# A change to a kernel

A Trainium2 kernel in raw Bass. Each change is traced through the code before it is run; then its result is given, and at the end why.

## The inputs

From the reference program:

~~~python
D_MODEL = 1024
BATCH = 1
SEQ = 1024
DEPTH = 1
ATT_HEADS = 16
ATT_HEAD_DIM = 64
KV_LATENT = 128
IDX_HEADS = 8
IDX_DIM = 64
TOPK_MAX = 256
Q_BLOCK = 128
REL_BUCKETS = 32
REL_MAX_DIST = 128
SSM_INNER = 2 * D_MODEL
SSM_HEAD_DIM = 64
SSM_HEADS = SSM_INNER // SSM_HEAD_DIM
SSM_GROUPS = 4
SSM_HEADS_PER_GROUP = SSM_HEADS // SSM_GROUPS
SSM_STATE = 128
SSM_CONV = 4
SSM_CHUNK = 128
SSM_XBC = SSM_INNER + 2 * SSM_GROUPS * SSM_STATE
FFN_DIM = 2816
FFN_CONV = 3
EPS = 1e-6
IN_SPLITS = (
    ATT_HEADS * ATT_HEAD_DIM,
    KV_LATENT,
    IDX_HEADS * IDX_DIM,
    IDX_DIM,
    IDX_HEADS,
    SSM_INNER,
    SSM_XBC,
    SSM_HEADS,
    D_MODEL,
    D_MODEL,
)
IN_COLS = sum(IN_SPLITS)
MEM_TOKENS = 256
ROPE_THETA = 10000.0
RMS_EPS = 1e-6
NEG_INF = -1e30
MLA_HEADS = 8
Q_LORA = 256
KV_LORA = 128
MLA_NOPE = 64
MLA_ROPE = 32
MLA_QK = MLA_NOPE + MLA_ROPE
MLA_V = 64
MLA_W = MLA_HEADS * MLA_V
DIFF_HEADS = 4
DIFF_D = 32
DIFF_V = 2 * DIFF_D
MEM_HEADS = 4
def setup_inputs(seed=0):
    out = dict(first_inputs(seed))
    for name, value in second_inputs(seed + 1).items():
        if name != "x":
            out[name + "_2"] = value
    return out
def setup_inputs(seed=0):
    import zlib
    import numpy as np
    out = dict(_drawn_inputs(seed))
    spreads = {}
    factors = {'kv_norm': 5.002,
     'conv_ssm_b': 6.474,
     'conv_ffn_b': 7.479,
     'norm_g_2': 8.0,
     'mla_q_norm_g_2': 8.0,
     'mla_kv_norm_g_2': 8.0,
     'mla_qn_g_2': 8.0,
     'mla_kn_g_2': 8.0,
     'diff_qn_g_2': 8.0,
     'diff_kn_g_2': 8.0,
     'diff_lambda_2': 3.97,
     'diff_subln_g_2': 8.0,
     'mem_norm_g_2': 8.0,
     'mem_qn_g_2': 8.0,
     'mem_kn_g_2': 8.0}
    for name, (base, spread) in spreads.items():
        noise = np.random.default_rng([zlib.crc32(name.encode()), seed]).standard_normal(out[name].shape)
        drawn = base * np.exp(spread * noise) if base else spread * noise
        out[name] = __import__('jax').numpy.asarray(drawn.astype(out[name].dtype))
    for name, factor in factors.items():
        out[name] = (out[name] * factor).astype(out[name].dtype)
    return out
~~~

## The kernel

This version passes the check below. Parts that the changes do not touch are left out, as marked.

~~~python
import math
from contextlib import ExitStack
import numpy as np
import concourse.bass as bass
from concourse import mybir
F32 = mybir.dt.float32
BF16 = mybir.dt.bfloat16
I32 = mybir.dt.int32
F32R = mybir.dt.float32r
ALU = mybir.AluOpType
ACT = mybir.ActivationFunctionType
AX = mybir.AxisListType
P = 128
S = 1024
D = 1024
TT = S // P
KT = D // P
EPS = 1e-6
HEADS, HD = 16, 64
# ... lines 20 to 22 left out
INNER = 2048
SSMH = 32
GROUPS = 4
HPG = SSMH // GROUPS
CONV = 4
FFN = 2816
FT = FFN // P
XT = (INNER + 2 * GROUPS * 128) // P
O_Q, O_C, O_QI, O_KI, O_WI, O_Z, O_X, O_DT, O_GA, O_GS = (
# ... lines 32 to 34 left out
MLAH, NOPE, ROPE, MQK = 8, 64, 32, 96
DH, DD = 8, 32
# ... lines 37 to 41 left out
Kf = 1024
# ... lines 43 to 52 left out
def hybrid_two_blocks(nc, t):
    ctx = ExitStack()
    with ctx:
        def sb(name, shape, dt=F32):
            return ctx.enter_context(nc.sbuf_tensor(name, shape, dt))
        def sem(name):
            return ctx.enter_context(nc.semaphore(name))
# ... lines 60 to 62 left out
        def rounded(off):
            if off not in rounded_tiles:
                rounded_tiles[off] = nc.alloc_sbuf_tensor_at(f"rounded{off}", [P, Kf], F32R,
                                                             offset=arena_at + int(off * Kf) * 4)
            return rounded_tiles[off][:, :]
        def at(off, *shape):
            o, n = int(off * Kf), int(np.prod(shape))
            v = arena[:, o:o + n]
            if len(shape) == 2:
                v = v.rearrange("p (a b) -> p a b", b=shape[1])
            if len(shape) == 3:
                v = v.rearrange("p (a b c) -> p a b c", b=shape[1], c=shape[2])
            return v
        ident = sb("ident", [P, P])
        tri = sb("tri", [P, P])
        after = sb("after", [P, P])
# ... lines 79 to 82 left out
        cols = sb("cols", [P, 4, P])
# ... lines 84 to 108 left out
        def dram(name, shape):
            return nc.dram_tensor(name, shape, F32, kind="Internal").ap()
# ... lines 111 to 116 stand in the diff
        psum = ctx.enter_context(nc.psum_tensor("psum", [P, 8, 512], F32))
# ... lines 118 to 122 left out
        tile_of, before = {}, {}
        def bank(name, n=1):
            b = turn[0] if turn[0] + n <= 8 else 0
            turn[0] = (b + n) % 8
            before[name] = owner[b:b + n]
            used[b] += 1
            owner[b:b + n] = [(b, used[b])] * n
            tile_of[name] = (b, used[b], n)
            return psum_of(name)
        def psum_of(name):
            b, _, n = tile_of[name]
            return psum[:, b, :] if n == 1 else psum[:, b:b + n, :].rearrange("p a b -> p (a b)")
        def full(name):
            return filled[tile_of[name][0]]
        def completed(name):
            return filled[tile_of[name][0]], tile_of[name][1]
        def empty(name):
            return evacuated[tile_of[name][0]]
        def written(name):
            return evacuated[tile_of[name][0]], tile_of[name][1] + 1
        def vacated(name, k=0):
            b, count = before[name][k]
            return evacuated[b], count + 1
# ... lines 146 to 151 left out
        spent_by = {}
        def weight(name, pieces, gate=0, split=False):
# ... lines 154 to 166 left out
        def loaded(name):
            i, count = weights[name]
            return wslot_in[i], count
        def weight_at(name, n):
            base = arena[:, (41 + weights[name][0]) * Kf:(42 + weights[name][0]) * Kf]
            return base[:, 0:(Kf // n) * n].rearrange("p (a b) -> p a b", b=n)
        def split(name):
# ... lines 174 to 180 stand in the diff
        w_in2 = kp(t["w_in_2"][0])
        def w_cols(name, w, k0, kn, lo, n, gate=0, split=False):
            weight(name, [(kn, n, 0, n, w[:, k0:k0 + kn, lo:lo + n])], gate, split)
        def w_wide(name, w, kn, lo, n, gate=0, split=False):
            for k in range(0, kn, 2):
                w_cols((name, k), w, k, 2, lo, n, gate, split)
# ... lines 187 to 189 left out
        w_cols("c", w_in, 0, 8, O_C, LAT)
        weight("small", [(8, 40, 0, 8, w_in[:, :, O_WI:O_WI + 8]), (8, 40, 8, 40, w_in[:, :, O_DT:O_DT + 32])])
# ... lines 192 to 212 stand in the diff
            w_cols(("up", j, 1), w_up, 0, 8, FFN + P * j, P, split=True)
# ... lines 214 to 218 left out
        for c, (lo, n) in enumerate(IN2):
# ... lines 220 to 227 left out
        squared = sem("squared")
# ... lines 229 to 232 left out
        relu_used = sem("relu_used")
        exp_ready = sem("exp_ready")
        out_ready = sem("out_ready")
        phase_done = sem("phase_done")
        z_out = [sem(f"z_out{i}") for i in range(4)]
        hT_out = sem("hT_out")
# ... lines 239 to 247 stand in the diff
        step_made = sem("step_made")
# ... lines 249 to 252 left out
        gated = sem("gated")
# ... lines 254 to 261 stand in the diff
        high_made = sem("high_made")
        parts_made = sem("parts_made")
        mem_in = sem("mem_in")
# ... lines 265 to 271 stand in the diff
        w_small_in = sem("w_small_in")
# ... lines 273 to 278 left out
        hT = at(0, KT, S)
        x_tok = at(8, TT, D)
        hs = at(16, 2, D)
        qT = at(8, KT, S)
        attT = qT
# ... lines 284 to 297 left out
        bias_row = at(38.75, 384 // 2 * 2)
# ... lines 299 to 314 stand in the diff
        zc = [at(10 + 2 * n, INNER) for n in range(2)]
# ... lines 316 to 318 left out
        btok = [at(43 + 0.5 * n, 512) for n in range(2)]
# ... lines 320 to 330 stand in the diff
        actT = at(16, FT, S)
        act_parts = [[[rounded(off + n) for n in range(2)] for off in offs]
# ... lines 333 to 353 left out
        squared_n = {}
# ... lines 355 to 379 left out
        sq_order = ([("x", i) for i in range(TT)] + [("ssd", c) for c in range(TT)] + [("h2", i) for i in range(TT)]
                    + [("mem", i) for i in range(2)])
# ... lines 382 to 388 stand in the diff
        def parts(name):
            return parts_made, part_order.index(name) + 1
        def down_step(c, k):
            return c * (FT - 1) + k + 1
# ... lines 393 to 443 left out
        def _(pe):
            def mm(out, lhsT, rhs, start=True, stop=True):
                return pe.matmul(out, lhsT, rhs, start=start, stop=stop)
# ... lines 447 to 455 left out
            def stationary_weights(name, wnames, xT, both=False):
# ... lines 457 to 462 left out
                for half in range(2):
# ... lines 464 to 475 left out
                    if not both:
                        last.then_inc(full((*name, half)), 1)
# ... lines 478 to 489 stand in the diff
                pe.wait_ge(*vacated(name))
                pe.wait_ge(*vacated(name, 1))
                n = 0
                for wn in wnames:
# ... lines 494 to 507 stand in the diff
                ws = [weight_at((name, k), n) for k in range(0, kn, 2)]
                for tt in range(TT):
                    out = bank((*name, tt))
                    pe.wait_ge(*vacated((*name, tt)))
                    for k in range(kn):
                        last = mm(out[:, 0:n], xT[:, k, tt * P:(tt + 1) * P], ws[k // 2][:, k % 2, :],
# ... lines 514 to 520 stand in the diff
                for s in range(n + 4):
                    if s < n:
                        u = units[s]
                        out = bank(("S", base + s), 1 if u["nk"] <= 4 else 2)
                        pe.wait_ge(*vacated(("S", base + s)))
# ... lines 526 to 563 left out
            def norm_tiles(key, src, n0, tiles, before=None):
                for tt in tiles:
                    pe.wait_ge(scaled, n0 + tt + 1)
                    for half in range(2):
                        four((key, tt, half), [src[:, tt % 2, (4 * half + n) * P:(4 * half + n + 1) * P] for n in range(4)])
# ... lines 569 to 578 left out
            for tt in range(TT):
                out = bank(("c", tt))
                pe.wait_ge(*vacated(("c", tt)))
                for k in range(KT):
                    mm(out[:, 0:LAT], hT[:, k, tt * P:(tt + 1) * P], wc[:, k, :], k == 0, k == KT - 1)
# ... lines 584 to 590 stand in the diff
                pe.wait_ge(*written(("qi", j, 1)))
# ... lines 592 to 603 left out
            for wn, key in (("w_uk", "ukT"), ("w_uv", "uvT")):
                pe.wait_ge(*loaded(wn))
# ... lines 606 to 616 stand in the diff
                for half in range(2):
                    out = bank(("kT", j, half))
                    pe.wait_ge(*vacated(("kT", j, half)))
                    mm(out, ukT[:, j * P:(j + 1) * P], ckvT[:, half * 512:half * 512 + 512]).then_inc(full(("kT", j, half)), 1)
# ... lines 621 to 629 left out
            def att_transposed(i):
                pe.wait_ge(*written(("O", HEADS * i + HEADS - 1)))
                for half in range(2):
                    four(("aT", i, half), [att[:, 0, (4 * half + n) * P:(4 * half + n + 1) * P] for n in range(4)])
            attend(units1, 0, att_transposed)
# ... lines 635 to 641 stand in the diff
                here = slice(c * P, (c + 1) * P)
# ... lines 643 to 675 left out
            for n in range(NG + 4):
# ... lines 677 to 689 left out
                if n >= 4 and (n - 4) % GROUPS == 3:
                    cc = (n - 4) // GROUPS
                    pe.wait_ge(ynorm, cc + 1)
                    for q in range(4):
# ... lines 694 to 725 stand in the diff
# ... lines 726 to 732 left out
            def memory():
# ... lines 734 to 740 left out
                for tt in range(2):
                    out = bank(("mem", tt))
                    pe.wait_ge(*vacated(("mem", tt)))
                    for k in range(KT):
# ... lines 745 to 751 stand in the diff
                outs = [bank(("dn", c, tt)) for tt in range(TT)]
                for tt in range(TT):
                    pe.wait_ge(*vacated(("dn", c, tt)))
                for k in range(FT):
# ... lines 756 to 759 left out
                    pe.wait_ge(*parts(("act", c, k)))
                    for tt in range(TT):
                        here = slice(tt * P, (tt + 1) * P)
                        last = three(outs[tt], ah[:, here], al[:, here], wh[:, k % 2, :], wl[:, k % 2, :],
                                     k == 0, k == FT - 1)
# ... lines 765 to 775 stand in the diff
            for tt in range(TT):
                for half in range(2):
                    pe.wait_ge(*written(("h3", tt, half)))
# ... lines 779 to 831 left out
        def _(sp):
# ... lines 833 to 848 left out
            def relative_bias():
# ... lines 850 to 854 left out
                sp.dma_start(biasT, src).then_inc(bias_in, 16)
            def gate_rows():
                sp.wait_ge(phase_done, 4 * 3)
                for c in range(TT):
                    if c >= 2:
# ... lines 860 to 885 stand in the diff
                    sp.dma_start(dst, src).then_inc(wslot_in[slot], 16)
                if n == len(order) - 1:
                    sp.dma_start(xo.rearrange("p a n -> p (a n)"), x3_d).then_inc(back_in[3], 16)
# ... lines 889 to 893 left out
        def _(pool):
# ... lines 895 to 900 left out
            def split_weights(*names):
                for name in names:
                    raw = weight_at(name, P)
                    high_part, low_part = parts_at(name, P)
                    pool.wait_ge(*loaded(name))
                    pool.tensor_copy(high_part, raw)
                    pool.drain()
                    pool.tensor_tensor(out=low_part, in0=raw, in1=high_part.bitcast(F32),
                                       op=ALU.subtract).then_inc(weights_split, 1)
# ... lines 910 to 923 left out
# ... lines 924 to 937 stand in the diff
            for n in range(NG + 4):
# ... lines 939 to 945 left out
                if n >= 6 and (n - 6) % GROUPS == 0:
# ... lines 947 to 954 stand in the diff
            for j in range(FT):
                split_weights(("up", j, 0), ("up", j, 1))
# ... lines 957 to 983 left out
        def _(act):
            def copy(out, name, src=None, func=ACT.Copy, scale=1.0):
                act.wait_ge(*completed(name))
                src = psum_of(name) if src is None else src
                act.activation(out, src, func, scale=scale).then_inc(empty(name), 1)
            def high_part(out, src):
                return act.activation(out, src, ACT.Copy).then_inc(high_made, 1)
            def square_sum(name, src, junk, k=None):
                act.drain()
                ins = act.activation(junk, src, ACT.Square, accum_out=stat_of(name, k))
                return ins
            def scale_tile(name, key, src, buf, tt, first=False):
                if not first and tt >= 2:
                    act.wait_ge(*completed((key, tt - 2, 1)))
                act.wait_ge(*rooted(name))
                r = stat_of(name)
                act.activation(buf[:, tt % 2, :], src, ACT.Copy, scale=r).then_inc(scaled, 1)
# ... lines 1001 to 1022 left out
            for i in range(2, TT):
                for h in range(IDXH):
                    if n >= 2:
                        act.wait_ge(relu_used, n - 1)
# ... lines 1027 to 1040 stand in the diff
                for tt in range(TT):
                    slot = n % 4
                    if n >= 4:
                        act.wait_ge(z_out[slot], 16 * (n // 4))
                    copy(zbuf[:, slot, :], ("z", c, tt), func=ACT.Silu)
# ... lines 1046 to 1060 stand in the diff
                for half in range(2):
                    copy(kT[:, j, half * 512:half * 512 + 512], ("kT", j, half))
            def attend(units, base):
                n = len(units)
                for s in range(n + 3):
# ... lines 1066 to 1075 left out
                    if 0 <= s - 3 and units[s - 3]["ph"] == "a" and units[s - 3]["h"] == HEADS - 1:
                        i = units[s - 3]["i"]
# ... lines 1078 to 1083 stand in the diff
                            act.wait_ge(*completed(("O", g - 3)))
                        pT = rings_of(g)[2][g % 3]
                        for grp in range(last_group(u) + 1):
# ... lines 1087 to 1108 stand in the diff
            for n in range(NG + 4):
# ... lines 1110 to 1127 left out
                if n >= 7 and (n - 7) % GROUPS == 0:
                    cc = (n - 7) // GROUPS
                    for q in range(4):
                        act.wait_ge(*completed(("yt", cc, q)))
                        src = psum_of(("yt", cc, q))
                        for m in range(4):
                            ins = act.activation(yT[:, 4 * q + m, cc * P:(cc + 1) * P], src[:, m * P:(m + 1) * P], ACT.Copy,
                                                 scale=cols[:, 1, 4 * q + m:4 * q + m + 1])
# ... lines 1136 to 1156 stand in the diff
                high_part(h2hi[k], h2T[:, k, :])
            for j in range(FT):
                act.wait_ge(*written(("ug", j)))
# ... lines 1160 to 1176 left out
                        scale_tile(("mem", tt), "mx", memx[:, tt, :], hs3, tt)
# ... lines 1178 to 1262 left out
        def _(dve):
            def tt_(out, a, b, op):
                return dve.tensor_tensor(out=out, in0=a, in1=b, op=op)
            def stt(out, a, scalar, b, op0, op1):
                return dve.scalar_tensor_tensor(out=out, in0=a, scalar=scalar, in1=b, op0=op0, op1=op1)
            def mean(name, n):
                v = stat_of(name)
                dve.tensor_scalar(v, v, 1.0 / n, EPS, ALU.mult, ALU.add).then_inc(mean_ready, 1)
            def heads(ap, n):
                return ap.rearrange("p (h c) -> p h c", h=n)
            def with_gain(key, dst, m, col, tiles):
                for tt in tiles:
                    for half in range(2):
                        dve.wait_ge(*completed((key, tt, half)))
# ... lines 1277 to 1282 stand in the diff
            src = psum_of("cols")
            for m, r in enumerate(COL_ROWS):
                ins = dve.tensor_copy(cols[:, m, 0:r], src[:, m * P:m * P + r])
            ins.then_inc(empty("cols"), 1)
# ... lines 1287 to 1304 left out
            for i in range(2, TT):
                nk = (i + 1) * P
                sc = scores[:, score_off[i]:score_off[i] + nk]
                for h in range(IDXH):
                    dve.wait_ge(*written(("ix", i, h)))
                    w = craw[:, i, LAT + h:LAT + h + 1]
                    if h == 0:
                        dve.tensor_scalar(sc, rel[:, n % 2, 0:nk], w, None, ALU.mult).then_inc(relu_used, 1)
                    else:
                        stt(sc, rel[:, n % 2, 0:nk], w, sc, ALU.mult, ALU.add).then_inc(relu_used, 1)
                    dve.drain()
# ... lines 1316 to 1321 stand in the diff
                with dve.Fori(0, TOPK // 8):
# ... lines 1323 to 1364 left out
            def attend(units, base):
                n = len(units)
                for s in range(n + 3):
# ... lines 1368 to 1381 left out
                    if s >= 3:
# ... lines 1383 to 1400 left out
                        else:
# ... lines 1402 to 1404 left out
                            else:
                                tt_(r, r, lam[:, 4:5], ALU.mult)
                                dve.drain()
                                ins = stt(d, o, r, d, ALU.mult, ALU.add)
                        ins.then_inc(empty(("O", g)), 1)
# ... lines 1410 to 1428 stand in the diff
            tri4 = bc(tri[:, :], GROUPS, 1)
            def ssd_front(c):
                for g in range(GROUPS):
                    dve.wait_ge(*completed(("xt", c, g)))
# ... lines 1433 to 1476 left out
            for n in range(NG + 3):
# ... lines 1478 to 1488 left out
                if n >= 6 and (n - 6) % GROUPS == 0:
                    cc = (n - 6) // GROUPS
                    dve.wait_ge(squared, squared_n[("ssd", cc)])
                    mean(("ssd", cc), INNER // GROUPS)
                    y = heads(yb[cc % 2], GROUPS)
                    dve.wait_ge(*rooted(("ssd", cc)))
# ... lines 1495 to 1510 stand in the diff
                part = x[:, tt, c * 512:(c + 1) * 512]
                dve.wait_ge(*completed((key, c, tt)))
# ... lines 1513 to 1531 stand in the diff
                dve.wait_ge(silu_made, j + 1)
# ... lines 1533 to 1750 left out
~~~

## The check

Each version is built for the chip and then run in the instruction-level simulator with its race detector on. The run must end, and the outputs must be finite and agree with the reference within bounds. A version can fail by a data race, a semaphore race, a deadlock, NaN or inf, wrong values, a read of memory that it has not written, or a refusal by the build. The simulator fills memory that was never written with NaN and refuses most reads of bytes that still belong to an earlier tile. The race detector takes semaphore waits and drains, with what follows from them, as order. Queue order serves between TensorE's matmuls and transposes, except in the row-tile case below; on another engine it does not order a compute instruction's write after an earlier compute instruction's read, whatever the distance. It also counts as data races, when nothing orders them, two engines on one PSUM bank and 32-partition quadrant, reads included; two matmuls from different row tiles of one tiling mode into one bank and quadrant; and two Pool instructions in which different Q7 cores both read or both write the same 16 partitions, the cores being counted from each operand's start partition. A wait on an engine's compute instruction covers its earlier compute instructions. Most reads of SBUF or PSUM bytes last written under another tensor's name are refused, padding included.

## Change 1, to the kernel above

~~~diff
--- before.py
+++ after.py
@@ -111,6 +111,7 @@
         hT_d = dram("hT_d", [P, KT * S])
         attT_d = dram("attT_d", [P, KT * S])
         z_d = dram("z_d", [S, INNER])
+        gate_d = dram("gate_d", [2, KT, P, S])
         bias_d = dram("bias_d", [HEADS, P, 384])
         x1_d = dram("x1_d", [P, TT * D])
         x3_d = dram("x3_d", [P, TT * D])
@@ -174,7 +175,7 @@
             return weights_split, split_order.index(name) + 1
         def parts_at(name, n):
             i = weights[name][0]
-            return [rounded(41 + s).rearrange("p (a b) -> p a b", b=n) for s in (i + 1, i)]
+            return [rounded(41 + s)[:, 0:(Kf // n) * n].rearrange("p (a b) -> p a b", b=n) for s in (i + 1, i)]
         def kp(ap):
             return ap.rearrange("(k p) n -> p k n", p=P)
         w_in = kp(t["w_in"][0])
@@ -192,21 +193,23 @@
         for n in ("w_uk", "w_uv"):
             w_cols(n, t[n][0].rearrange("h d c -> (h d) c").rearrange("(k p) n -> p k n", p=P), 0, 8, 0, LAT)
         for j in range(8):
-            w_cols(("q", j), w_in, 0, 8, O_Q + P * j, P)
+            w_cols(("q", j), w_in, 0, 8, O_Q + P * j, P, split=True)
         for c in range(4):
-            w_wide(("z", c), w_in, 8, O_Z + 512 * c, 512)
+            w_wide(("z", c), w_in, 8, O_Z + 512 * c, 512, split=True)
+        for g, o in enumerate((O_GS, O_GA)):
+            for j in range(KT):
+                w_cols(("gate", g, j), w_in, 0, 8, o + P * j, P, split=True)
         PH_SSM, PH_MERGE, PH_OUT2 = 2, 4, 10
         for j in range(XT):
-            w_cols(("x", j), w_in, 0, 8, O_X + P * j, P, PH_SSM)
+            w_cols(("x", j), w_in, 0, 8, O_X + P * j, P, PH_SSM, True)
         w_so, w_ao, w_o = kp(t["w_ssm_out"][0]), kp(t["w_att_out"][0]), kp(t["w_out"][0])
+        for half in range(2):
+            for j in range(KT):
+                w_cols(("so", half, j), w_so, 8 * half, 8, P * j, P, PH_MERGE, True)
         for j in range(KT):
-            w_cols(("so", j, 0), w_so, 0, 8, P * j, P, PH_MERGE)
-            w_cols(("so", j, 1), w_so, 8, 8, P * j, P, PH_MERGE)
-            w_cols(("gs", j), w_in, 0, 8, O_GS + P * j, P, PH_MERGE)
-            w_cols(("ga", j), w_in, 0, 8, O_GA + P * j, P, PH_MERGE)
-            w_cols(("ao", j), w_ao, 0, 8, P * j, P, PH_MERGE)
+            w_cols(("ao", j), w_ao, 0, 8, P * j, P, PH_MERGE, True)
         for c in range(2):
-            w_wide(("o", c), w_o, 8, 512 * c, 512)
+            w_wide(("o", c), w_o, 8, 512 * c, 512, split=True)
         w_up, w_dn = kp(t["w_ffn_up"][0]), kp(t["w_ffn_down"][0])
         for j in range(FT):
             w_cols(("up", j, 0), w_up, 0, 8, P * j, P, split=True)
@@ -239,9 +242,6 @@
         attT_out = sem("attT_out")
         bias_out = sem("bias_out")
         bias_in = sem("bias_in")
-        conv_ready = sem("conv_ready")
-        conv_used = sem("conv_used")
-        u_used = sem("u_used")
         dt_made = sem("dt_made")
         dt_steps = sem("dt_steps")
         z_in = [sem(f"z_in{i}") for i in range(2)]
@@ -254,8 +254,10 @@
         ynorm = sem("ynorm")
         back_in = [sem(f"back_in{i}") for i in range(6)]
         x_again = sem("x_again")
-        gate_made = sem("gate_made")
+        gate_out = [sem(f"gate_out{i}") for i in range(2)]
+        gate_in = sem("gate_in")
         merged_ready = sem("merged_ready")
+        rows_spent = sem("rows_spent")
         resid = sem("resid")
         x1_out = sem("x1_out")
         silu_made = sem("silu_made")
@@ -265,7 +267,6 @@
         nf_in = sem("nf_in")
         x3_out = sem("x3_out")
         pos_in = sem("pos_in")
-        pads = sem("pads")
         dn_spent = sem("dn_spent")
         angle = sem("angle")
         trig = sem("trig")
@@ -299,16 +300,19 @@
         craw = at(39.5, TT, 168)
         rel = at(16, 2, S)
         kT, v = at(16, KT, S), at(41, TT, D)
-        dtmp = [at(23 + 0.25 * n, TT * SSMH) for n in range(4)]
+        hAhi, hAlo = [[rounded(off + k) for k in range(KT)] for off in (16, 0)]
+        gate_stage = at(37.5, 2, S)
+        dtmp = [at(25 + 0.25 * n, TT * SSMH) for n in range(4)]
         def rings(l_off, p_offs, pt_off):
             return ([at(l_off + n, S) for n in range(2)], [at(q, S) for q in p_offs],
                     [at(pt_off + n, S) for n in range(3)])
         A1 = rings(25, (27, 28, 38.5), 35.5)
         att = at(39.5, 1, D)
-        uB = [at(8 + 1.25 * n, 3 + S) for n in range(2)]
-        accB = [at(11 + n, S) for n in range(2)]
+        hBhi, hBlo = [[rounded(off + k) for k in range(KT)] for off in (8, 0)]
         xsT, bT, cT = at(16, 16, S), at(32, 4, S), at(36, 4, S)
         yT = xsT
+        def xbc_at(j):
+            return xsT[:, j, :] if j < 16 else bT[:, j - 16, :] if j < 20 else cT[:, j - 20, :]
         xdt = [at(0 + 2 * n, INNER) for n in range(2)]
         yb = [at(4 + 2 * n, INNER) for n in range(2)]
         state = at(8, INNER)
@@ -320,11 +324,14 @@
         cbm = [at(44 + 0.5 * n, 512) for n in range(2)]
         yoff = at(45, 512)
         junk = at(45.5, 512)
-        hTd, attTd = at(0, KT, S), at(8, KT, S)
+        yhi, ylo = [[rounded(off + k) for k in range(2 * KT)] for off in (0, 16)]
+        attTd = at(0, KT, S)
+        ahi, alo = [[rounded(off + k) for k in range(KT)] for off in (16, 0)]
         mergedT = at(32, KT, S)
-        gate_s = at(40, S)
-        x1 = at(0, TT, D)
-        hsE, junkE = at(16, 2, D), at(18, D)
+        mhi, mlo = [[rounded(off + k) for k in range(KT)] for off in (24, 32)]
+        gate = at(40, S)
+        x1, x1E = at(0, TT, D), at(16, TT, D)
+        hsE, junkE = at(24, 2, D), at(40, D)
         h2T = at(8, KT, S)
         h2hi, h2lo = [[rounded(off + k) for k in range(KT)] for off in (0, 8)]
         accF = [at(38 + n, S) for n in range(2)]
@@ -382,7 +389,8 @@
         for n in range(TT + 2):
             sq_order += ([("x3", n)] if n < TT else []) + ([("h3", n - 2)] if n >= 2 else [])
         squared_n = {name: n + 1 for n, name in enumerate(sq_order)}
-        part_order = [("h2", k) for k in range(KT)]
+        part_order = [(key, k) for key, n in (("hA", KT), ("hB", KT), ("y", 2 * KT), ("att", KT), ("m", KT), ("h2", KT))
+                      for k in range(n)]
         part_order += [("act", c, k) for c in range(2) for k in range(FT)]
         def high(name):
             return high_made, part_order.index(name) + 1
@@ -478,12 +486,12 @@
                 if both:
                     last.then_inc(full(name), 1)
                 for wn in wnames:
-                    spent_by[wn] = name if both else (*name, 1)
+                    spent_by[wn] = completed(name if both else (*name, 1))
             def three(out, whigh, wlow, xhigh, xlow, first, last):
                 mm(out, whigh, xlow, first, False)
                 mm(out, whigh, xhigh, False, False)
                 return mm(out, wlow, xhigh, False, last)
-            def stationary_parts(name, wnames, xhigh, xlow, key=None):
+            def stationary_parts(name, wnames, xhigh, xlow, key=None, n0=0):
                 for wn in wnames:
                     pe.wait_ge(*split(wn))
                 out2 = bank(name, 2)
@@ -494,14 +502,14 @@
                     wh, wl = parts_at(wn, P)
                     for k in range(8):
                         if key is not None:
-                            pe.wait_ge(*parts((key, n)))
+                            pe.wait_ge(*parts((key, n0 + n)))
                         for lo in (0, 512):
-                            last = three(out2[:, lo:lo + 512], wh[:, k, :], wl[:, k, :], xhigh[n][:, lo:lo + 512],
-                                         xlow[n][:, lo:lo + 512], n == 0, n == 8 * len(wnames) - 1)
+                            last = three(out2[:, lo:lo + 512], wh[:, k, :], wl[:, k, :], xhigh[n0 + n][:, lo:lo + 512],
+                                         xlow[n0 + n][:, lo:lo + 512], n == 0, n == 8 * len(wnames) - 1)
                         n += 1
                 last.then_inc(full(name), 1)
                 for wn in wnames:
-                    spent_by[wn] = name
+                    spent_by[wn] = completed(name)
             def token_rows(name, n, kn, xT):
                 for k in range(0, kn, 2):
                     pe.wait_ge(*loaded((name, k)))
@@ -514,7 +522,30 @@
                                   k == 0, k == kn - 1)
                     last.then_inc(full((*name, tt)), 1)
                 for k in range(0, kn, 2):
-                    spent_by[(name, k)] = (*name, TT - 1)
+                    spent_by[(name, k)] = completed((*name, TT - 1))
+            rows_step = [0]
+            def token_rows_parts(name, n, kn, xhigh, xlow, key=None):
+                outs = [bank((*name, tt)) for tt in range(TT)]
+                for tt in range(TT):
+                    pe.wait_ge(*vacated((*name, tt)))
+                for k in range(kn):
+                    if k % 2 == 0:
+                        pe.wait_ge(*split((name, k)))
+                    wh, wl = parts_at((name, k - k % 2), n)
+                    if key is not None:
+                        pe.wait_ge(*parts((key, k)))
+                    for tt in range(TT):
+                        here = slice(tt * P, (tt + 1) * P)
+                        last = three(outs[tt][:, 0:n], xhigh[k][:, here], xlow[k][:, here], wh[:, k % 2, :], wl[:, k % 2, :],
+                                     k == 0, k == kn - 1)
+                        if k == kn - 1:
+                            last.then_inc(full((*name, tt)), 1)
+                    if k == kn - 1:
+                        spent_by[(name, k - 1)] = completed((*name, TT - 1))
+                    elif k % 2:
+                        last.then_inc(rows_spent, 1)
+                        rows_step[0] += 1
+                        spent_by[(name, k - 1)] = rows_spent, rows_step[0]
             def attend(units, base, after_block):
                 n = len(units)
                 pending = None
@@ -584,7 +615,7 @@
                 for k in range(KT):
                     last = mm(out[:, LAT:LAT + 40], hT[:, k, tt * P:(tt + 1) * P], wsm[:, k, :], k == 0, k == KT - 1)
                 last.then_inc(full(("c", tt)), 1)
-            spent_by["c"] = spent_by["small"] = ("c", TT - 1)
+            spent_by["c"] = spent_by["small"] = completed(("c", TT - 1))
             for half in range(2):
                 pe.wait_ge(*written(("ki", half)))
             for j in range(4):
@@ -606,11 +637,14 @@
                 w = weight_at(wn, P)
                 for half in range(2):
                     four((key, half), [w[:, 4 * half + n, :] for n in range(4)])
-                spent_by[wn] = (key, 1)
+                spent_by[wn] = completed((key, 1))
             for j in range(8):
-                stationary_weights(("q", j), [("q", j)], hT)
+                stationary_parts(("q", j), [("q", j)], hAhi, hAlo, "hA" if j == 0 else None)
             for c in range(4):
-                token_rows(("z", c), 512, 8, hT)
+                token_rows_parts(("z", c), 512, 8, hAhi, hAlo)
+            for g in range(2):
+                for j in range(KT):
+                    stationary_parts(("gate", g, j), [("gate", g, j)], hAhi, hAlo)
             end_phase(pe)
             pe.wait_ge(phase_done, 4 * 1)
             for j in range(8):
@@ -635,7 +669,7 @@
             end_phase(pe)
             pe.wait_ge(phase_done, 4 * 2)
             for j in range(XT):
-                stationary_weights(("xc", j), [("x", j)], hT)
+                stationary_parts(("xc", j), [("x", j)], hBhi, hBlo, "hB" if j == 0 else None)
             end_phase(pe)
             pe.wait_ge(phase_done, 4 * 3)
             def ssd_front(c):
@@ -694,32 +728,16 @@
                         four(("yt", cc, q), [yb[cc % 2][:, (4 * q + m) * P:(4 * q + m + 1) * P] for m in range(4)])
             end_phase(pe)
             pe.wait_ge(phase_done, 4 * 4)
+            for half in range(2):
+                for j in range(KT):
+                    stationary_parts(("so", half, j), [("so", half, j)], yhi, ylo, "y" if j == 0 else None, 8 * half)
             for j in range(KT):
-                stationary_weights(("so", j), [("so", j, 0), ("so", j, 1)], yT, True)
-                if j == 0:
-                    for s in back_in[0:2]:
-                        pe.wait_ge(s, 16)
-                stationary_weights(("gs", j), [("gs", j)], hTd, True)
-                stationary_weights(("ga", j), [("ga", j)], hTd, True)
-                stationary_weights(("ao", j), [("ao", j)], attTd, True)
+                stationary_parts(("ao", j), [("ao", j)], ahi, alo, "att" if j == 0 else None)
             end_phase(pe)
             pe.wait_ge(phase_done, 4 * 5)
-            pe.wait_ge(merged_ready, KT)
-            token_rows(("o", 0), 512, 8, mergedT)
-            for k in range(0, 8, 2):
-                pe.wait_ge(*loaded((("o", 1), k)))
-            ws = [weight_at((("o", 1), k), 512) for k in range(0, 8, 2)]
-            for tt in range(TT + 2):
-                if tt < TT:
-                    out = bank(("o", 1, tt))
-                    pe.wait_ge(*vacated(("o", 1, tt)))
-                    for k in range(KT):
-                        last = mm(out, mergedT[:, k, tt * P:(tt + 1) * P], ws[k // 2][:, k % 2, :], k == 0, k == KT - 1)
-                    last.then_inc(full(("o", 1, tt)), 1)
-                if tt >= 2:
-                    norm_tiles("h2", hsE, TT, [tt - 2])
-            for k in range(0, 8, 2):
-                spent_by[(("o", 1), k)] = ("o", 1, TT - 1)
+            for c in range(2):
+                token_rows_parts(("o", c), 512, 8, mhi, mlo, "m" if c == 0 else None)
+            norm_tiles("h2", hsE, TT, range(TT))
             for tt in range(TT):
                 for half in range(2):
                     pe.wait_ge(*written(("h2", tt, half)))
@@ -745,7 +763,7 @@
                         last = mm(out, memT[:, k, tt * P:(tt + 1) * P], ws[k // 2][:, k % 2, :], k == 0, k == KT - 1)
                     last.then_inc(full(("mem", tt)), 1)
                 for k in range(0, 8, 2):
-                    spent_by[("mem", k)] = ("mem", 1)
+                    spent_by[("mem", k)] = completed(("mem", 1))
                 pe.wait_ge(sq_ready, 1)
                 four(("kmT",), [memkv[:, n % 2, (n // 2) * P:(n // 2 + 1) * P] for n in range(4)])
             for c in range(2):
@@ -765,11 +783,11 @@
                         if k == FT - 1:
                             last.then_inc(full(("dn", c, tt)), 1)
                     if k == FT - 1:
-                        spent_by[(("dn", c), k - 1)] = ("dn", c, TT - 1)
+                        spent_by[(("dn", c), k - 1)] = completed(("dn", c, TT - 1))
                     else:
                         last.then_inc(dn_spent, 1)
                         if k % 2:
-                            spent_by[(("dn", c), k - 1)] = down_step(c, k)
+                            spent_by[(("dn", c), k - 1)] = dn_spent, down_step(c, k)
                 if c == 0:
                     memory()
             norm_tiles("h3", hs3, 2 * TT + 2, range(TT))
@@ -860,26 +878,25 @@
                         sp.wait_ge(gated, c - 1)
                     sp.dma_start(zc[c % 2], z_d[c * P:(c + 1) * P, :]).then_inc(z_in[c % 2], 16)
             def branch_inputs():
-                sp.dma_start(hTd.rearrange("p k s -> p (k s)"), hT_d).then_inc(back_in[0], 16)
+                sp.wait_ge(*completed(("so", 0, KT - 1)))
                 sp.dma_start(attTd.rearrange("p k s -> p (k s)"), attT_d).then_inc(back_in[1], 16)
+            def tokens_again():
+                sp.wait_ge(phase_done, 4 * 1)
+                sp.dma_start(hT.rearrange("p k s -> p (k s)"), hT_d).then_inc(back_in[0], 16)
             def residual():
-                sp.wait_ge(phase_done, 4 * 5)
-                sp.dma_start(x1, t["x"][0].rearrange("(a p) n -> p a n", p=P)).then_inc(x_again, 16)
+                sp.wait_ge(*completed(("ao", KT - 1)))
+                sp.dma_start(x1E, t["x"][0].rearrange("(a p) n -> p a n", p=P)).then_inc(x_again, 16)
             def mla_weights():
                 sp.wait_ge(phase_done, 4 * 8)
                 sp.dma_start(wuq, kp(t["w_uq_2"][0])).then_inc(w_small_in, 16)
                 sp.dma_start(wukv, t["w_ukv_2"][0]).then_inc(w_small_in, 16)
-            ahead = {"w_uk": relative_bias, ("so", 0, 0): gate_rows, ("gs", 0): branch_inputs,
-                     ("up", 0, 0): residual, (("o2", 0), 0): mla_weights}
+            ahead = {"w_uk": relative_bias, ("x", 0): tokens_again, ("so", 0, 0): gate_rows,
+                     ("so", 1, 4): branch_inputs, (("o", 1), 0): residual, (("o2", 0), 0): mla_weights}
             for n, (name, slot, earlier, pieces, gate) in enumerate(order):
                 if name in ahead:
                     ahead[name]()
                 for tile in earlier:
-                    last = spent_by[tile]
-                    if isinstance(last, int):
-                        sp.wait_ge(dn_spent, last)
-                    else:
-                        sp.wait_ge(*completed(last))
+                    sp.wait_ge(*spent_by[tile])
                 if gate:
                     sp.wait_ge(phase_done, 4 * gate)
                 for dst, src in pieces:
@@ -924,14 +941,14 @@
             pool.drain()
             pool.sem_inc(consts_made, 1)
             power(*[("x", i) for i in range(TT)], "ckv")
+            split_weights(*[("q", j) for j in range(8)])
+            split_weights(*[(("z", c), k) for c in range(4) for k in range(0, 8, 2)])
+            split_weights(*[("gate", g, j) for g in range(2) for j in range(KT)])
             end_phase(pool)
             pool.wait_ge(phase_done, 4 * 1)
             end_phase(pool)
             pool.wait_ge(phase_done, 4 * 2)
-            for u in uB:
-                pool.memset(u[:, 0:CONV - 1], 0.0)
-            pool.drain()
-            pool.sem_inc(pads, 1)
+            split_weights(*[("x", j) for j in range(XT)])
             end_phase(pool)
             pool.wait_ge(phase_done, 4 * 3)
             NG = TT * GROUPS
@@ -947,8 +964,11 @@
                     power(("ssd", (n - 6) // GROUPS))
             end_phase(pool)
             pool.wait_ge(phase_done, 4 * 4)
+            split_weights(*[("so", half, j) for half in range(2) for j in range(KT)])
+            split_weights(*[("ao", j) for j in range(KT)])
             end_phase(pool)
             pool.wait_ge(phase_done, 4 * 5)
+            split_weights(*[(("o", c), k) for c in range(2) for k in range(0, 8, 2)])
             power(*[("h2", i) for i in range(TT)])
             end_phase(pool)
             pool.wait_ge(phase_done, 4 * 6)
@@ -1027,14 +1047,16 @@
                     nk = (i + 1) * P
                     copy(rel[:, n % 2, 0:nk], ("ix", i, h), psum_of(("ix", i, h))[:, 0:nk], ACT.Relu)
                     n += 1
+            act.wait_ge(relu_used, n)
+            for k in range(KT):
+                high_part(hAhi[k], hT[:, k, :])
             for half in range(2):
                 copy(ckvT[:, half * 512:half * 512 + 512], ("ckvT", half), scale=cols[:, 1, 43:44])
             for key, dst in (("ukT", ukT), ("uvT", uvT)):
                 for half in range(2):
                     copy(dst[:, half * 512:half * 512 + 512], (key, half))
             for j in range(8):
-                for half in range(2):
-                    copy(qT[:, j, half * 512:half * 512 + 512], ("q", j, half), scale=-HD ** -0.5)
+                copy(qT[:, j, :], ("q", j), scale=-HD ** -0.5)
             act.wait_ge(bias_out, 16)
             n = 0
             for c in range(4):
@@ -1046,15 +1068,23 @@
                     act.wait_ge(*written(("z", c, tt)))
                     act.dma_start(z_d[tt * P:(tt + 1) * P, c * 512:(c + 1) * 512], zbuf[:, slot, :]).then_inc(z_out[slot], 16)
                     n += 1
+            for s in z_out:
+                act.wait_ge(s, 16 * 8)
+            for n in range(2 * KT):
+                g, j, slot = n // KT, n % KT, n % 2
+                if n >= 2:
+                    act.wait_ge(gate_out[slot], 16 * (n // 2))
+                copy(gate_stage[:, slot, :], ("gate", g, j), func=ACT.Sigmoid)
+                act.wait_ge(*written(("gate", g, j)))
+                act.dma_start(gate_d[g, j], gate_stage[:, slot, :]).then_inc(gate_out[slot], 16)
             act.wait_ge(dt_steps, 1)
             act.activation(dtmp[1], dtmp[0], ACT.Exp, scale=-1.0)
             act.wait_ge(rows_in, 16 * len(ROWS))
             act.activation(r_alog, r_alog, ACT.Exp).then_inc(dt_steps, 1)
             act.wait_ge(dt_steps, 3)
             act.activation(dtmp[0], dtmp[2], ACT.Ln).then_inc(dt_steps, 1)
-            for s in z_out:
-                act.wait_ge(s, 16 * 8)
-            act.wait_ge(hT_out, 16)
+            for s in gate_out:
+                act.wait_ge(s, 16 * KT)
             end_phase(act)
             act.wait_ge(phase_done, 4 * 1)
             for j in range(8):
@@ -1078,6 +1108,9 @@
                         for half in range(2):
                             copy(attT[:, 4 * half:4 * half + 4, i * P:(i + 1) * P], ("aT", i, half),
                                  psum_of(("aT", i, half)).rearrange("p (a b) -> p a b", b=P))
+                        act.wait_ge(*written(("aT", i, 1)))
+                        act.dma_start(attT_d.rearrange("p (k s) -> p k s", k=KT)[:, :, i * P:(i + 1) * P],
+                                      attT[:, :, i * P:(i + 1) * P]).then_inc(attT_out, 16)
                     if 0 <= s - 1 < n:
                         u, g = units[s - 1], base + s - 1
                         if s - 1 >= 3:
@@ -1087,22 +1120,15 @@
                             w = min(4, u["nk"] - 4 * grp) * P
                             copy(pT[:, grp * 512:grp * 512 + w], ("T", g, grp), psum_of(("T", g, grp))[:, 0:w])
             attend(units1, 0)
-            act.wait_ge(*written(("aT", TT - 1, 1)))
-            act.dma_start(attT_d, attT.rearrange("p k s -> p (k s)")).then_inc(attT_out, 16)
-            act.wait_ge(attT_out, 16)
+            act.wait_ge(attT_out, 16 * TT)
             end_phase(act)
             act.wait_ge(phase_done, 4 * 2)
-            for j in range(XT + 1):
-                if j < XT:
-                    if j >= 2:
-                        act.wait_ge(conv_ready, j - 1)
-                    for half in range(2):
-                        lo = CONV - 1 + half * 512
-                        copy(uB[j % 2][:, lo:lo + 512], ("xc", j, half))
-                if j >= 1:
-                    act.wait_ge(conv_ready, j)
-                    dst = xsT[:, j - 1, :] if j <= 16 else bT[:, j - 17, :] if j <= 20 else cT[:, j - 21, :]
-                    act.activation(dst, accB[(j - 1) % 2], ACT.Silu).then_inc(conv_used, 1)
+            act.wait_ge(back_in[0], 16)
+            for k in range(KT):
+                high_part(hBhi[k], hT[:, k, :])
+            for j in range(XT):
+                act.wait_ge(*written(("xc", j)))
+                act.activation(xbc_at(j), xbc_at(j), ACT.Silu)
             end_phase(act)
             act.wait_ge(phase_done, 4 * 3)
             NG = TT * GROUPS
@@ -1136,21 +1162,33 @@
                         ins.then_inc(empty(("yt", cc, q)), 1)
             end_phase(act)
             act.wait_ge(phase_done, 4 * 4)
+            def gate_again(n):
+                act.dma_start(gate, gate_d[n // KT, n % KT]).then_inc(gate_in, 16)
+            gate_again(0)
+            for k in range(2 * KT):
+                high_part(yhi[k], yT[:, k, :])
             for j in range(KT):
-                if j >= 1:
-                    act.wait_ge(merged_ready, j)
-                copy(gate_s, ("gs", j), func=ACT.Sigmoid)
-                copy(mergedT[:, j, :], ("ga", j), func=ACT.Sigmoid)
+                copy(mergedT[:, j, :], ("so", 0, j))
+            for n in range(1, 2 * KT + 1):
+                act.wait_ge(merged_ready, n)
+                if n < 2 * KT:
+                    gate_again(n)
+                if n in (4, 5):
+                    act.wait_ge(back_in[1], 16)
+                    for k in range(4 * (n - 4), 4 * (n - 4) + 4):
+                        high_part(ahi[k], attTd[:, k, :])
+                if n > KT:
+                    high_part(mhi[n - KT - 1], mergedT[:, n - KT - 1, :])
             end_phase(act)
             act.wait_ge(phase_done, 4 * 5)
             for n in range(TT + 1):
                 if n < TT:
                     act.wait_ge(*written(("o", 1, n)))
-                    square_sum(("h2", n), x1[:, n, :], junkE).then_inc(squared, 1)
+                    square_sum(("h2", n), x1E[:, n, :], junkE).then_inc(squared, 1)
+                    act.dma_start(x1_d[:, n * D:(n + 1) * D], x1E[:, n, :]).then_inc(x1_out, 16)
                 if n >= 1:
-                    scale_tile(("h2", n - 1), "h2", x1[:, n - 1, :], hsE, n - 1)
-            act.dma_start(x1_d, x1.rearrange("p a n -> p (a n)")).then_inc(x1_out, 16)
-            act.wait_ge(x1_out, 16)
+                    scale_tile(("h2", n - 1), "h2", x1E[:, n - 1, :], hsE, n - 1)
+            act.wait_ge(x1_out, 16 * TT)
             end_phase(act)
             act.wait_ge(phase_done, 4 * 6)
             for k in range(KT):
@@ -1277,6 +1315,9 @@
                         src = psum_of((key, tt, half)).rearrange("p (a b) -> p a b", b=P)
                         g = cols[:, m, col + 4 * half:col + 4 * half + 4]
                         tt_(dst[:, 4 * half:4 * half + 4, tt * P:(tt + 1) * P], src, bc(g, P), ALU.mult).then_inc(empty((key, tt, half)), 1)
+            def low_part(name, out, src, high_part):
+                dve.wait_ge(*high(name))
+                return tt_(out, src, high_part.bitcast(F32), ALU.subtract).then_inc(parts_made, 1)
             for b in range(8):
                 dve.sem_inc(evacuated[b], 1)
             dve.wait_ge(*completed("cols"))
@@ -1316,6 +1357,9 @@
                     n += 1
                 tt_(sc[:, nk - P:nk], sc[:, nk - P:nk], future, ALU.add)
                 dve.drain()
+            dve.wait_ge(hT_out, 16)
+            for k in range(KT):
+                low_part(("hA", k), hAlo[k], hT[:, k, :], hAhi[k])
             for i in range(2, TT):
                 nk = (i + 1) * P
                 sc = scores[:, score_off[i]:score_off[i] + nk]
@@ -1410,19 +1454,18 @@
             attend(units1, 0)
             end_phase(dve)
             dve.wait_ge(phase_done, 4 * 2)
-            dve.wait_ge(pads, 1)
+            for k in range(KT):
+                low_part(("hB", k), hBlo[k], hT[:, k, :], hBhi[k])
             for j in range(XT):
-                dve.wait_ge(*written(("xc", j, 0)))
-                dve.wait_ge(*written(("xc", j, 1)))
-                if j >= 2:
-                    dve.wait_ge(conv_used, j - 1)
-                a, u = accB[j % 2], uB[j % 2]
-                dve.tensor_scalar(a, u[:, 3:3 + S], cols[:, 0, 3 * XT + j:3 * XT + j + 1],
+                dve.wait_ge(*completed(("xc", j)))
+                a, u = xbc_at(j), psum_of(("xc", j))
+                dve.tensor_scalar(a, u, cols[:, 0, 3 * XT + j:3 * XT + j + 1],
                                   cols[:, 0, CONV * XT + j:CONV * XT + j + 1], ALU.mult, ALU.add)
                 for m in (2, 1, 0):
                     dve.drain()
-                    ins = stt(a, u[:, m:m + S], cols[:, 0, m * XT + j:m * XT + j + 1], a, ALU.mult, ALU.add)
-                ins.then_inc(conv_ready, 1)
+                    ins = stt(a[:, 3 - m:S], u[:, 0:S - 3 + m], cols[:, 0, m * XT + j:m * XT + j + 1], a[:, 3 - m:S],
+                              ALU.mult, ALU.add)
+                ins.then_inc(empty(("xc", j)), 1)
             end_phase(dve)
             dve.wait_ge(phase_done, 4 * 3)
             NG = TT * GROUPS
@@ -1495,16 +1538,29 @@
                     tt_(y, y, bc(stat_of(("ssd", cc)), 512), ALU.mult).then_inc(ynorm, 1)
             end_phase(dve)
             dve.wait_ge(phase_done, 4 * 4)
+            for k in range(2 * KT):
+                low_part(("y", k), ylo[k], yT[:, k, :], yhi[k])
             for j in range(KT):
-                dve.wait_ge(*written(("gs", j)))
-                dve.wait_ge(*completed(("so", j)))
-                tt_(gate_s, gate_s, psum_of(("so", j)), ALU.mult).then_inc(empty(("so", j)), 1)
-                dve.wait_ge(*written(("ga", j)))
                 m = mergedT[:, j, :]
-                dve.wait_ge(*completed(("ao", j)))
-                tt_(m, m, psum_of(("ao", j)), ALU.mult).then_inc(empty(("ao", j)), 1)
+                dve.wait_ge(*written(("so", 0, j)))
+                dve.wait_ge(*completed(("so", 1, j)))
+                tt_(m, m, psum_of(("so", 1, j)), ALU.add).then_inc(empty(("so", 1, j)), 1)
                 dve.drain()
-                tt_(m, m, gate_s, ALU.add).then_inc(merged_ready, 1)
+                dve.wait_ge(gate_in, 16 * (j + 1))
+                tt_(m, m, gate, ALU.mult).then_inc(merged_ready, 1)
+                if j in (4, 5):
+                    for k in range(4 * (j - 4), 4 * (j - 4) + 4):
+                        low_part(("att", k), alo[k], attTd[:, k, :], ahi[k])
+            for j in range(KT + 1):
+                if j < KT:
+                    m = mergedT[:, j, :]
+                    dve.wait_ge(gate_in, 16 * (KT + j + 1))
+                    dve.wait_ge(*completed(("ao", j)))
+                    tt_(gate, gate, psum_of(("ao", j)), ALU.mult).then_inc(empty(("ao", j)), 1)
+                    dve.drain()
+                    tt_(m, m, gate, ALU.add).then_inc(merged_ready, 1)
+                if j >= 1:
+                    low_part(("m", j - 1), mlo[j - 1], mergedT[:, j - 1, :], mhi[j - 1])
             end_phase(dve)
             dve.wait_ge(phase_done, 4 * 5)
             def add_to(x, key, c, tt):
@@ -1513,19 +1569,16 @@
                 tt_(part, part, psum_of((key, c, tt)), ALU.add).then_inc(empty((key, c, tt)), 1)
             dve.wait_ge(x_again, 16)
             for tt in range(TT):
-                add_to(x1, "o", 0, tt)
+                add_to(x1E, "o", 0, tt)
             for n in range(TT + 2):
                 if n < TT:
-                    add_to(x1, "o", 1, n)
+                    add_to(x1E, "o", 1, n)
                     dve.wait_ge(squared, squared_n[("h2", n)])
                     mean(("h2", n), D)
                 if n >= 2:
                     with_gain("h2", h2T, 1, 16, [n - 2])
             end_phase(dve)
             dve.wait_ge(phase_done, 4 * 6)
-            def low_part(name, out, src, high_part):
-                dve.wait_ge(*high(name))
-                return tt_(out, src, high_part.bitcast(F32), ALU.subtract).then_inc(parts_made, 1)
             for k in range(KT):
                 low_part(("h2", k), h2lo[k], h2T[:, k, :], h2hi[k])
             def gate_times_value(j):
~~~

### Trace

1. Hunks in order.
 - `gate_d` DRAM tensor added.
 - `parts_at` sliced to `(Kf // n) * n`.
 - q, z, gate, x, so, ao and o weights become split. Order is now q, z, gate, x, so(half, j), ao, o.
 - Semaphores `conv_ready`, `conv_used`, `u_used`, `gate_made`, `pads` go; `gate_out`, `gate_in`, `rows_spent` come.
 - Arena maps: hA 16/0, hB 8/0, y 0/16, att 16/0, m 24/32, x1E 16, hsE 24, junkE 40, gate 40, gate_stage 37.5, dtmp 25.
 - `part_order` extended.
 - PE: `spent_by` holds (semaphore, count) pairs; `token_rows_parts` is new; phases 0, 2, 4 and 5 use parts. The interleaved o1/h2 loop becomes all o tiles, then `norm_tiles("h2", hsE, TT, range(TT))`.
 - SP: `tokens_again`, moved `branch_inputs` and `residual`.
 - Pool: splits in phases 0, 2, 4 and 5; pad memsets removed.
 - ACT: high parts, gate staging, one attT DMA per block, x1 DMA per tile.
 - DVE: low parts, convolution from PSUM, new merge, adds into x1E.

2. Slice in `parts_at`. n = 128 gives 8·128 = 1024; n = 512 gives 2·512 = 1024. The split of a wide tile views it as 8×128, the same 1024 elements. Legal.

3. Phase 0: is hT still read when `hAlo` overwrites offsets 0..7? PE reads of hT (c, ki, qi) precede the last ix matmul. DVE has waited on every ix tile through `written(("ix", i, h))`. The DRAM copy is covered by `dve.wait_ge(hT_out, 16)`, which also replaces the wait removed from ACT. ACT writes `hAhi` over `rel` only after `act.wait_ge(relu_used, n)`, n = 48. The other phase 0 tenants of 18..23 and 25 are in lines left out.

4. Gate staging. n = 2 waits slot 0 at 16, n = 15 waits slot 1 at 112, and the end waits for 128 on each, which is eight DMAs per semaphore. The overlap with `bias_row` (38.75..) closes on ACT's earlier `bias_out` wait.

5. `token_rows_parts`. `rows_spent` is incremented at k = 1, 3, 5 and the list counter moves with it; k = 7 uses the fill of tile TT-1. Keys `(name, k - 1)` match `w_wide`.

6. Phase 1 to 2. Eight DMAs of attT give 128 = 16·TT, waited before the phase ends. `tokens_again` reloads 0..7 after `phase_done` 4; ACT waits `back_in[0]` 16, and DVE follows through `high_made`. Convolution: m = 2 adds u[0:1023] to a[1:1024], m = 0 adds u[0:1021] to a[3:1024], so the zero pads are no longer needed. A drain stands before each step. One input is PSUM and one SBUF. ACT's in-place Silu waits `written(("xc", j))`.

7. Phase 4. attTd (0..7) lands on yhi[0..7] after `completed(("so", 0, KT - 1))`, the last reader of yhi[0..7] and ylo[0..7]. ACT writes ahi after `back_in[1]`. `gate_again(n)` follows `merged_ready` n, so one gate DMA is in flight; 16 DMAs reach 256, the last wait. mhi[0] (offset 24, formerly ylo[8]) needs `merged_ready` 9, hence ao(0) complete and all so tiles past. At j = 4 DVE waits for ACT's high parts, which need `merged_ready` 4 and `back_in[1]`. No cycle.

8. Phase 5 buffers: hsE (24, 25) overlaps mhi[0..1]. ACT first writes it after ("o", 1, 0) is evacuated, and that tile fills at k = 7, past k = 0 and 1 for all eight tiles. Closed. `residual` waits for ao(7) before writing over ahi.

9. Phase 5 banks. Call the turn t when ("o", 1) starts. `outs = [bank((*name, tt)) for tt in range(TT)]` takes eight single banks: ("o", 1, tt) sits at t+tt mod 8, and the turn returns to t. `norm_tiles` then allocates through `four((key, tt, half), ...)`. Its readers take `psum_of((key, tt, half)).rearrange("p (a b) -> p a b", b=P)` against four destination rows, so each half is 512 columns, one bank. Hence:
 - h2(0) halves follow o1 tiles 0, 1.
 - h2(1) halves follow tiles 2, 3.
 - h2(2) halves follow tiles 4, 5.
 - h2(3) halves follow tiles 6, 7.

 The body of `four` is left out; its bank must be vacated before reuse, as every printed allocation does.

10. Does DVE evacuate in time? Its loop is `add_to(x1E, "o", 1, n)`, then at n >= 2 `with_gain("h2", h2T, 1, 16, [n - 2])`.
 - n = 2: tiles 0..2 evacuated; h2(0) needs 0, 1. Runs.
 - n = 3: h2(1) needs 2, 3; tile 3 has just been added. Runs.
 - n = 4: tiles 0..4 evacuated; `with_gain` for [2] waits `completed(("h2", 2, 0))`, which runs after tile 4. It then waits `completed(("h2", 2, 1))`, whose bank belongs to ("o", 1, 5). That tile is evacuated only by `add_to` at n = 5, behind this wait.

11. Could another engine free it? The only `empty(("o", 1, 5))` increment is DVE's in `add_to`. PE stands at the vacancy of h2(2, 1), and DVE stands at its fill. ACT, at n = 5, waits `written(("o", 1, 5))`. The cycle is closed for every timing. The removed loop allocated o1 tiles one by one with h2(tt-2) between them, so h2 never stood behind an o1 tile that DVE reached later.

12. Weighing. Steps 2 to 8 show no earlier failure in the printed lines; unseen phase 0 tenants remain a small risk. The wait cycle between PE at h2(2, 1) and DVE at n = 4 is certain once phase 5 is reached. The forecast is a deadlock in the first block's output projection and norm.

Verdict before the run: it deadlocks (chance of passing: 4 in 100).

### Result

The version deadlocked.

~~~text
DeadlockException: Deadlock detected!
simulate(): machine quiescent with 28 timeline(s) still parked — deadlock:
  core 0 I-16546: parked on SemWait { wait: SyncWait { sync_type: semaphore, id: 106, ant_name: Some("filled6"), wait_mode: sem_ge_imm, wait_value: Some(120), wait_reg: None }, receive_overhead_ns: 0 }
  core 0 I-17293: parked on SemWait { wait: SyncWait { sync_type: semaphore, id: 137, ant_name: Some("mean_ready"), wait_mode: sem_ge_imm, wait_value: Some(23), wait_reg: None }, receive_overhead_ns: 35 }
  core 0 I-19710: parked on SemWait { wait: SyncWait { sync_type: semaphore, id: 111, ant_name: Some("evacuated3"), wait_mode: sem_ge_imm, wait_value: Some(87), wait_reg: None }, receive_overhead_ns: 4 }
  core 0 I-24080: parked on SemWait { wait: SyncWait { sync_type: semaphore, id: 103, ant_name: Some("filled3"), wait_mode: sem_ge_imm, wait_value: Some(87), wait_reg: None }, receive_overhead_ns: 7 }
[cut]
~~~

## Trying a fix

Steps 9 to 11 found this fault. With t = 6, `("o", 1, 5)` and `("h2", 2, 1)` share bank 3: `filled3` 87 fits DVE's wait, `evacuated3` 87 the vacancy. `mean_ready` 23 is likely Pool awaiting `("h2", 5)`. DVE must finish every `add_to` before any `with_gain`.

~~~diff
--- before.py
+++ after.py
@@ -1571,11 +1571,9 @@
             for tt in range(TT):
                 add_to(x1E, "o", 0, tt)
-            for n in range(TT + 2):
-                if n < TT:
-                    add_to(x1E, "o", 1, n)
-                    dve.wait_ge(squared, squared_n[("h2", n)])
-                    mean(("h2", n), D)
-                if n >= 2:
-                    with_gain("h2", h2T, 1, 16, [n - 2])
+            for n in range(TT):
+                add_to(x1E, "o", 1, n)
+                dve.wait_ge(squared, squared_n[("h2", n)])
+                mean(("h2", n), D)
+            with_gain("h2", h2T, 1, 16, range(TT))
             end_phase(dve)
             dve.wait_ge(phase_done, 4 * 6)
~~~

DVE empties all eight o tiles before its first wait for an h2 bank. ACT squares tile 7 only after `scale_tile` of tile 5, which needs `("h2", 3, 1)` full; that bank is free once DVE has added tile 7, before its wait for `squared`. Bank reuse from `("h2", 4, 0)` on is served by the later `with_gain`. Counts and buffers stay the same. The remaining risk is a wrong value that the deadlock hid in phases 0 to 5, or a race in what it kept from running. Chance of passing: 82 in 100.

The patched version passed the check.

The run confirms that the deadlock is gone and that no race or wrong value hid behind it; the patched version was not run on a chip. The cause's "DVE must finish every `add_to` before any `with_gain`" is too strong: `("h2", k)` needs o tiles only up to 2k + 1, for k up to 3. The patch cures the fault but adds more order than needed: the first `with_gain` calls could still stand between the later adds in DVE's stream.

## Why change 1 failed

The rule comes from the code: a bank is refilled only after its previous tile is evacuated, and one DVE stream evacuates both the o tiles and the h2 tiles here.

Before the change, PE interleaved h2(tt-2) with the o tiles, so h2 never needed a later tile evacuated.

A chip would hang too, since these are real semaphore waits; not run.

The trace in hindsight. The forecast was right. Steps 9 to 11 decided it, and the patched version's pass bears them out: only the order of DVE's loop was changed.

Step 9 rested on the left-out body of `four`; the result supports its assumption that the bank must be vacated first. Step 3 left the other phase 0 tenants open and step 4 did not see the readers of `bias_row`; the patched version's pass shows no fault there in the simulator.

To carry over. When a matmul loop changes from one bank per trip to allocating all eight tiles first, list which tile each following allocation displaces, and check that the evacuation of that tile does not stand, directly or through another engine, behind a wait for the new one.
